# A change to a kernel

A Trainium2 kernel in raw Bass. Each change is traced through the code before it is run; then its result is given, and at the end why.

## The inputs

From the reference program:

~~~python
D_MODEL = 2048
BATCH = 1
SEQ = 256
DEPTH = 1
CTX_LEN = 256
GRID_W = 64
GLA_HEADS = 4
GLA_V_WIDTH = D_MODEL // 2
GLA_K_WIDTH = GLA_V_WIDTH // 2
GLA_HEAD_K = GLA_K_WIDTH // GLA_HEADS
GLA_HEAD_V = GLA_V_WIDTH // GLA_HEADS
GLA_GATE_RANK = 16
GLA_GATE_TEMP = 16.0
GLA_CHUNK = 64
HY_WIDTH = D_MODEL // 2
HY_EMB_DIM = 33
HY_FILTER_HIDDEN = 64
HY_N_INNER = 2
HY_FAST_DECAY = 0.3
HY_SLOW_DECAY = 1.5
HY_DECAY_TARGET = 1e-2
FFN_HIDDEN = ((8 * D_MODEL // 3 + 255) // 256) * 256
NORM_EPS = 1e-6
IN_SIZES = (GLA_K_WIDTH, GLA_K_WIDTH, GLA_V_WIDTH, GLA_GATE_RANK, GLA_GATE_RANK,
            GLA_V_WIDTH, 3 * HY_WIDTH, 2 * D_MODEL)
IN_WIDTH = sum(IN_SIZES)
IN_OFFSETS = tuple(sum(IN_SIZES[:i + 1]) for i in range(len(IN_SIZES) - 1))
CTX_COL_START = IN_SIZES[0]
CTX_COL_END = sum(IN_SIZES[:5])
kernel_name = "hybrid_gla_hyena_dit_layer"
~~~

The reference program's inputs, by name, type and shape:

~~~text
x: float32 [1, 256, 2048]
c: float32 [1, 2048]
ctx: float32 [1, 256, 2048]
c_ctx: float32 [2048]
w_ada: float32 [1, 2048, 12288]
b_ada: float32 [1, 12288]
norm_pre_mix: float32 [1, 2048]
norm_post_mix: float32 [1, 2048]
norm_pre_ffn: float32 [1, 2048]
norm_post_ffn: float32 [1, 2048]
w_in: float32 [1, 2048, 10272]
gla_wg_f: float32 [1, 16, 512]
gla_bg_f: float32 [1, 512]
gla_wg_b: float32 [1, 16, 512]
gla_bg_b: float32 [1, 512]
gla_norm: float32 [1, 256]
hy_short_w: float32 [1, 3, 3072]
hy_short_b: float32 [1, 3072]
hy_emb_w: float32 [1, 33, 64]
hy_emb_b: float32 [1, 64]
hy_mlp_w: float32 [1, 2, 64, 64]
hy_mlp_b: float32 [1, 2, 64]
hy_freq: float32 [1, 3, 64]
hy_out_w: float32 [1, 64, 2048]
hy_skip: float32 [1, 1024]
p_gla: float32 [1, 1024, 2048]
p_hy: float32 [1, 1024, 2048]
w_out: float32 [1, 2048, 2048]
ffn_gate: float32 [1, 2048, 5632]
ffn_up: float32 [1, 2048, 5632]
ffn_down: float32 [1, 5632, 2048]
~~~

## The kernel

This version passes the check below. Parts that the changes do not touch are left out, as marked.

~~~python
import math
from contextlib import ExitStack
import numpy as np
import concourse.bass as bass
from concourse import mybir
D, SEQ, CTX = 2048, 256, 256
HEADS, DK, DV, RANK = 4, 128, 256, 16
KW_, VW_ = HEADS * DK, HEADS * DV
CHUNK, TEMP = 64, 16.0
HY, EMB, HID = 1024, 33, 64
FFN = 5632
EPS = 1e-6
P = 128
KD = D // P
# ... lines 15 to 18 left out
K_ID, K_ONE, K_TRI, K_TRC, K_REL, K_FWD = 0, 128, 256, 640, 896, 1408
K_SEL = K_FWD + 1024
K_END = K_SEL + 32
def layer(nc, x, c, ctxt, c_ctx, w_ada, b_ada, n_pre_mix, n_post_mix, n_pre_ffn, n_post_ffn, w_in,
# ... lines 23 to 27 left out
    MUL, ADD, SUB = ALU.mult, ALU.add, ALU.subtract
    es = ExitStack()
    with es:
        def sem(name):
            return es.enter_context(nc.semaphore(name))
        KB = 1024
        O_RAW, O_HI, O_A2, O_ACC, O_GB = 0, 32 * KB, 48 * KB, 56 * KB, 64 * KB
        O_HX, O_RC, O_M, O_C = 72 * KB, 104 * KB, 136 * KB, 192 * KB
        O_COL = O_C + K_END * 4
# ... lines 37 to 49 left out
        acc = at("acc", O_ACC, [P, D])
        grow = at("grow", O_GB, [P, D])
# ... lines 52 to 111 left out
        pa = at("pa", O_M + 38 * KB, [P, 2, SEQ])
# ... lines 113 to 119 left out
        hf = at("hf", O_M, [P, FFN // P, SEQ])
        ft = at("ft", O_M + 44 * KB, [P, 4, 512])
# ... lines 122 to 125 left out
        col1 = at("col1", O_COL, [P, P])
        col2 = at("col2", O_COL + 512, [P, 112])
        modc = at("modc", O_COL + 960, [P, 6, KD])
# ... lines 129 to 134 left out
        ones = cp[:, K_ONE:K_ONE + P]
# ... lines 136 to 141 left out
        B_SH1, B_SC1, B_SH2, B_SC2, N_MIX, N_FFN = 32, 48, 64, 80, 96, 112
        G_NORM, SH_W, SH_B, SKIP, L_B, L_F = 0, 2, 74, 98, 106, 109
        ps = es.enter_context(nc.psum_tensor("ps", [P, 4096], f32))
        def bank(b, n=1):
            return ps[:, 512 * b:512 * (b + n)]
        def halves(b, part):
            return bank(b, 2).rearrange("p (t h n) -> p t h n", t=2, h=2)[:, :, part, :]
        kk_dram = nc.dram_tensor("kk_dram", [P, 4 * HY], f32, kind="Internal").ap()
        s_const = sem("s_const")
        s_vec = sem("s_vec")
        s_zero = sem("s_zero")
        s_x, s_ctx = sem("s_x"), sem("s_ctx")
        s_rms, s_norm = sem("s_rms"), sem("s_norm")
        s_lrw, s_tri = sem("s_lrw"), sem("s_tri")
        s_win = sem("s_win")
        ada_in = [sem(f"ada_in{i}") for i in range(3)]
        ada_mm, ada_rows = sem("ada_mm"), sem("ada_rows")
        ada_cols, ada_mod = sem("ada_cols"), sem("ada_mod")
        turned, evt_done, hx_done = sem("turned"), sem("evt_done"), sem("hx_done")
        flt_pe, flt_dve = sem("flt_pe"), sem("flt_dve")
        spec_pe, spec_act = sem("spec_pe"), sem("spec_act")
        kv_pe, kv_ev = sem("kv_pe"), sem("kv_ev")
        s_id, s_vec1 = sem("s_id"), sem("s_vec1")
        t_sem = {e: sem(f"start_{e}") for e in "pda"}
        w_in_s = [sem(f"w_in{i}") for i in range(RING)]
        hi_done, lo_done, mm_done = sem("hi_done"), sem("lo_done"), sem("mm_done")
        ev_act, ev_dve, gate_done = sem("ev_act"), sem("ev_dve"), sem("gate_done")
        x_sem = {e: sem(f"step_{e}") for e in "pda"}
        a2_in = [sem(f"a2_in{i}") for i in range(2)]
        a2_done = sem("a2_done")
        s_wgz, s_kks, s_kkl, s_inv = sem("s_wgz"), sem("s_kks"), sem("s_kkl"), sem("s_inv")
# ... lines 173 to 182 stand in the diff
        y_sq, y_row, y_sum = sem("y_sq"), sem("y_row"), sem("y_sum")
        s_out = sem("s_out")
        c_act, c_dve, c_pe = sem("c_act"), sem("c_dve"), sem("c_pe")
        NKV = 24
# ... lines 187 to 190 left out
        UNITS = [(None, "kv", u % 3, u // 3, False) for u in range(NKV)]
        UNITS += [(n, kind, i, q, q == cnt - 1) for n, (kind, i, cnt) in enumerate(GROUPS)
                  for q in range(cnt)]
        NM = len(UNITS)
        NG = FFN // 256
        NF = 8 * NG
# ... lines 197 to 210 left out
        STEPS = [("lrsum", 0, 25, "apd"), ("decay", 1, 30, "pad"), ("ctxw", 0, 32, "pad"),
                 ("ctxs", 0, 34, "pa"), ("decay", 0, 37, "pad"), ("kstate", 0, 39, "pad"),
                 ("kturn", 0, 41, "pad")]
        for h in range(HEADS):
# ... lines 215 to 226 stand in the diff
        def steps_at(u):
            return [n for n, s in enumerate(STEPS) if s[2] == u]
        def upto(table, engine, n):
            return sum(engine in s[-1] for s in table[:n + 1])
        def enter_step(eng, me, table, sems, n):
            order = table[n][-1]
            k = order.index(me)
            for e in (order[:k] if k else "pda"):
# ... lines 235 to 243 stand in the diff
        START += [("sine", i, "pda") for i in range(3)] + [("filt", 0, "pd")]
        def startno(name, i=0):
            return next(n for n, s in enumerate(START) if s[:2] == (name, i))
        NB = 8
# ... lines 248 to 268 left out
        def _(sp):
# ... lines 270 to 288 left out
            def weight_load(uu):
                if uu == 5:
                    sp.wait_ge(t_sem["p"], upto(START, "p", startno("filt")))
# ... lines 292 to 313 left out
            with sp.Fori(0, NG // 2) as it:
                for j in range(16):
                    w3 = (gate3, up3)[j // 4 % 2]
                    sp.wait_ge(mm_done, it * 16 + (NM + j - RING + 1))
                    sp.dma_start(raw[:, (NM + j) % RING, :].rearrange("p (k n) -> p k n", k=4),
                                 w3[:, 4 * (j % 4):4 * (j % 4) + 4,
                                    bass.ds(it * 512 + 256 * (j // 8), 256)]
                                 ).then_inc(w_in_s[(NM + j) % RING], 16)
            with sp.Fori(0, FFN // P // 4) as it:
                for j in range(8):
                    sp.wait_ge(mm_done, it * 8 + (NM + NF + j - RING + 1))
                    sp.dma_start(raw[:, (NM + NF + j) % RING, :],
                                 w_down[bass.ds(it * 512 + P * (j // 2), P),
                                        1024 * (j % 2):1024 * (j % 2) + 1024]
                                 ).then_inc(w_in_s[(NM + NF + j) % RING], 16)
# ... lines 329 to 335 left out
        def _(pool):
# ... lines 337 to 347 left out
            def a2_load(a):
                if a >= 2:
                    pool.wait_ge(a2_done, a - 1)
                r = a % 32
                c0 = D * A2_CHUNK[a // 32] + 1024 * (r % 2)
# ... lines 353 to 381 stand in the diff
        def _(act):
            mine = [0]
            def link(ins):
                mine[0] += 1
                ins.then_inc(c_act, 1)
                act.wait_ge(c_act, mine[0])
# ... lines 388 to 398 left out
            def start_step(name, i=0):
                enter_step(act, "a", START, t_sem, startno(name, i))
                done = t_sem["a"]
                if name == "turn":
                    act.wait_ge(s_zero, 3)
                    nc.scalar.activation(cs, col1[:, 0:2 * KD].rearrange("p (a k) -> p a k", a=2),
# ... lines 405 to 407 left out
            def square(t):
                act.wait_ge(s_ctx if t >= 2 else s_x, 16)
                link(nc.scalar.activation(junk[:], toks[:, t, :], ACT.Square,
# ... lines 411 to 475 left out
            def evac(n):
# ... lines 477 to 487 left out
                else:
# ... lines 489 to 492 left out
                    nc.scalar.activation(evc[:], halves(b, 1), ACT.Copy).then_inc(ev_act, 1)
# ... lines 494 to 498 left out
            def step(n):
                name, i, _, order = STEPS[n]
                enter_step(act, "a", STEPS, x_sem, n)
                done = x_sem["a"]
# ... lines 503 to 533 left out
                elif name == "uturn":
                    nc.scalar.activation(ut[:].rearrange("p a n -> p (a n)"), bank(0, 4), ACT.Copy
                                         ).then_inc(done, 1)
            for uu in range(NKV + 3, NM):
# ... lines 538 to 543 left out
                for n in steps_at(done):
                    if "a" in STEPS[n][3]:
# ... lines 546 to 555 left out
            for t in range(2):
# ... lines 557 to 559 left out
                if t == 0:
                    for uu in (NM, NM + 1):
                        first_high(uu)
            act.wait_ge(j_act, 3)
            nc.scalar.activation(st[:, 24:26], st[:, 22:24], ACT.Sqrt, bias=eps[:, 0:1],
                                 scale=1.0 / D).then_inc(j_act, 1)
            for uu in (NM + 2, NM + 3):
# ... lines 567 to 572 stand in the diff
                                     bias=modc[:, 5, j:j + 1], scale=modc[:, 4, j:j + 1]
                                     ).then_inc(n_act, 1)
            def high_at(base_u, j, slot, it=None, per=16):
                uu = base_u + j
                off = 0 if it is None else it * per
                use = 0 if it is None else it * (per // RING * 16)
# ... lines 579 to 582 left out
            with act.Fori(0, NG // 2) as it:
                for j in range(4, 20):
                    high_at(NM, j, j % 4, it)
                    if j in (10, 18):
                        k = (j - 10) // 8
                        act.wait_ge(mm_done, it * 16 + (NM + 8 * k + 8))
                        act.wait_ge(f_dve, it * 2 + (k + 1))
                        nc.scalar.activation(ft[:, 0].rearrange("p (t n) -> p t n", t=2),
                                             halves(4 * k, 1), ACT.Copy)
                        nc.scalar.activation(ft[:, 1].rearrange("p (t n) -> p t n", t=2),
                                             halves(4 * k + 2, 1), ACT.Copy).then_inc(f_act, 1)
                    if j in (11, 19):
                        k = (j - 11) // 8
                        act.wait_ge(f_add, it * 2 + (k + 1))
                        nc.scalar.activation(ft[:, 2], ft[:, 2], ACT.Silu).then_inc(f_silu, 1)
            def hidden_high(kt_i, slot, it=None):
                if kt_i >= 4:
                    if it is None:
                        act.wait_ge(mm_done, NM + NF + 2 * (kt_i - 3))
                    else:
                        act.wait_ge(mm_done, it * 8 + (NM + NF + 2 * (kt_i - 3)))
                src = hf[:, kt_i, :] if it is None else \
                    hf[:, bass.ds(it * 4 + kt_i, 1), :].rearrange("p a n -> p (a n)")
                nc.scalar.activation(hs[:, slot, 0:256], src, ACT.Copy).then_inc(hs_hi, 1)
            act.wait_ge(f_dve, 2)
            for k in range(2):
                hidden_high(k, k)
            for j in range(4, 8):
                if j % 2 == 0:
                    hidden_high(j // 2, j // 2)
                high_at(NM + NF, j, j % 4)
# ... lines 614 to 633 left out
        def _(dve):
            mine = [0]
            V = nc.vector
            def link(ins):
                mine[0] += 1
                ins.then_inc(c_dve, 1)
                dve.wait_ge(c_dve, mine[0])
# ... lines 641 to 643 left out
            def start_step(name, i=0):
                enter_step(dve, "d", START, t_sem, startno(name, i))
                done = t_sem["d"]
                if name == "turn":
                    if i == 0:
                        V.tensor_copy(col1[:], bank(4)[:, 0:P]).then_inc(done, 1)
# ... lines 650 to 714 left out
            def kv_evac(b, idx):
# ... lines 716 to 729 left out
                V.tensor_tensor(dst, bank(idx % 4), part, ADD).then_inc(kv_ev, 1)
# ... lines 731 to 768 left out
            def evac(n):
# ... lines 770 to 776 left out
                elif kind in ("g", "mg"):
                    if kind == "g":
                        dve.wait_ge(x_sem["p"], upto(STEPS, "p", stepno("ctxs")))
                    dst = (g if kind == "g" else mg)[:, 2 * i:2 * i + 2]
                    V.tensor_tensor(dst, halves(b, 0), evc[:], ADD).then_inc(ev_dve, 1)
                elif kind == "zh":
# ... lines 783 to 786 left out
                    for t in range(2):
                        j = 2 * i + t
                        ins = V.tensor_scalar(dst[:, t], evc[:, t], taps(1, j),
                                              col2[:, SH_B + j:SH_B + j + 1], MUL, ADD)
                    rows = lambda a, t: a[:, t].rearrange("p (r w) -> p r w", w=64)
                    link(ins)
                    for k, a, z in ((0, slice(1, 64), slice(0, 63)), (2, slice(0, 63), slice(1, 64))):
                        for t in range(2):
                            d = rows(dst, t)[:, :, a]
                            ins = V.scalar_tensor_tensor(d, rows(evc, t)[:, :, z], taps(k, 2 * i + t),
                                                         d, MUL, ADD)
                        if k == 0 or part == 2:
                            link(ins)
# ... lines 800 to 803 left out
                elif kind == "p":
                    dve.wait_ge(gate_done, 16)
                    V.tensor_tensor(pa[:], halves(b, 0), evc[:], ADD)
                    link(V.tensor_tensor(pb[:], halves(b + 2, 0), evh[:], ADD))
                    V.tensor_tensor(pa[:], pa[:], mg[:, 2 * i:2 * i + 2], MUL)
                    link(V.tensor_tensor(pb[:], pb[:], mg[:, KD + 2 * i:KD + 2 * i + 2], MUL))
                    link(V.tensor_tensor(pa[:], pa[:], pb[:], ADD))
                    link(V.tensor_copy(mer[:, 2 * i:2 * i + 2, 0:256], pa[:]))
                    V.tensor_tensor(mer[:, 2 * i:2 * i + 2, 256:512], pa[:],
                                    mer[:, 2 * i:2 * i + 2, 0:256].bitcast(f32), SUB
                                    ).then_inc(ev_dve, 1)
            def gated(i):
                dve.wait_ge(mm_done, last_unit(N_GRP["w"][i]) + 1)
                if i == 0:
                    dve.wait_ge(x_sem["d"], upto(STEPS, "d", stepno("row")))
                for t in range(2):
                    if t:
                        dve.wait_ge(w_sq, i + 1)
                    V.tensor_tensor(yt[:, t, 1024 * i:1024 * (i + 1)], bank(4 * i + 2 * t, 2),
                                    grow[:, 1024 * i:1024 * (i + 1)], MUL).then_inc(j_dve, 1)
            def a2(a):
                r = a % 32
                dve.wait_ge(a2_in[a % 2], 16 * (a // 2 + 1))
                src, dst = a2raw[:, a % 2, :], acc[:, 1024 * (r % 2):1024 * (r % 2 + 1)]
# ... lines 828 to 837 stand in the diff
                    V.scalar_tensor_tensor(dst, src, cs[:, 0, r // 2:r // 2 + 1], dst, MUL, ADD
                                           ).then_inc(a2_done, 1)
            def step(n):
                name, i, _, order = STEPS[n]
                enter_step(dve, "d", STEPS, x_sem, n)
                done = x_sem["d"]
                if name == "lrsum":
                    V.memset(lr[32:33, :], 1.0)
                    V.tensor_copy(lr[0:32, :], bank(0)[0:32, :]).then_inc(done, 1)
# ... lines 847 to 857 stand in the diff
                elif name == "row":
                    dve.wait_ge(s_row[1], 16)
                    V.tensor_tensor(grow[:], grow[:], acc[:], MUL).then_inc(done, 1)
                elif name == "decay":
# ... lines 862 to 887 left out
                elif name == "score":
                    for k in range(3):
                        for d in range(2):
# ... lines 891 to 894 left out
                            ins = V.scalar_tensor_tensor(sn[:, d, k, :], prev,
                                                         ex[:, d, ch // 2, 1, at_:at_ + 1],
                                                         ps[:, 256 * r:256 * (r + 1)], MUL, ADD)
# ... lines 898 to 906 left out
                elif name == "onorm":
# ... lines 908 to 911 left out
                    elif i == 2:
                        dve.wait_ge(done, upto(STEPS, "d", n - 1))
                        for e in range(2):
                            ins = V.tensor_tensor(o4[:, :, e, :], o4[:, :, e, :], ssq[:], MUL)
                    else:
                        dve.wait_ge(done, upto(STEPS, "d", n - 1))
# ... lines 918 to 922 left out
                elif name == "dft":
# ... lines 924 to 929 left out
                    link(V.tensor_tensor(tf[:, 3], bank(1), kr, MUL))
                    V.tensor_tensor(kr, tf[:, 0], tf[:, 1], SUB)
                    V.tensor_tensor(ki, tf[:, 2], tf[:, 3], ADD).then_inc(done, 1)
                elif name == "idft":
                    dve.wait_ge(ev_dve, N_GRP["zh"][-1] + 1)
                    for k in range(4):
                        ch = 4 * i + k
                        ins = V.scalar_tensor_tensor(yhy[:, ch, :], u_[:, ch, :],
                                                     col2[:, SKIP + ch:SKIP + ch + 1],
                                                     ps[:, 256 * k:256 * (k + 1)], MUL, ADD)
                    link(ins)
                    V.tensor_tensor(yhy[:, 4 * i:4 * i + 4], yhy[:, 4 * i:4 * i + 4],
                                    x0[:, 4 * i:4 * i + 4], MUL).then_inc(done, 1)
                elif name == "cut":
                    src, dst = ((ot, ohl), (yhy, yhl))[i]
                    link(V.tensor_copy(dst[:, :, 0:256], src[:]))
                    V.tensor_tensor(dst[:, :, 256:512], src[:], dst[:, :, 0:256].bitcast(f32), SUB
                                    ).then_inc(done, 1)
            for uu in range(NKV + 3, NM):
                unit_low(uu)
                for a in a2_at(uu):
                    a2(a)
# ... lines 952 to 957 left out
                for n in steps_at(done):
                    if "d" in STEPS[n][3]:
# ... lines 960 to 962 left out
            V.tensor_tensor(st[:, 16:18], st[:, 12:14], st[:, 14:16], ADD).then_inc(j_sum, 1)
            dve.wait_ge(j_act, 1)
            link(V.reciprocal(st[:, 20:22], st[:, 18:20]))
            dve.wait_ge(s_x1, 16)
            dve.wait_ge(j_dve, 4)
# ... lines 968 to 976 stand in the diff
                cols = slice(1024 * k, 1024 * (k + 1))
# ... lines 978 to 983 stand in the diff
                    dve.wait_ge(hi_done, NM + j // 4 + 1)
                    cut_low(NM + j // 4)
                dve.wait_ge(n_act, j + 1)
                if j == 0:
                    dve.wait_ge(mm_done, NM)
# ... lines 989 to 1022 stand in the diff
                    hf[:, bass.ds(it * 4 + kt_i, 1), :].rearrange("p a n -> p (a n)")
                V.tensor_tensor(hs[:, slot, 256:512], src, hs[:, slot, 0:256].bitcast(f32), SUB
                                ).then_inc(hs_lo, 1)
            for k in range(2):
                hidden_low(k, k)
            for j in range(4, 8):
                if j % 2 == 0:
                    hidden_low(j // 2, j // 2)
                low_at(NM + NF + j)
            with dve.Fori(0, (FFN // P - 4) // 4) as it:
                for j in range(8, 16):
                    if j % 2 == 0:
                        hidden_low(j // 2, j // 2 % 4, it)
                    low_at(NM + NF + j, it, 8)
            def scaled_row(t, half):
                cols = slice(1024 * half, 1024 * (half + 1))
                V.tensor_tensor(yo[:, t, cols], bank(4 * t + 2 * half, 2), grow[:, cols], MUL
                                ).then_inc(y_row, 1)
            def finish_tile(t):
                dve.wait_ge(y_sq, 2 * t + 2)
                V.tensor_tensor(st[:, 32 + t:33 + t], st[:, 28 + 2 * t:29 + 2 * t],
                                st[:, 29 + 2 * t:30 + 2 * t], ADD).then_inc(y_sum, 1)
                if t:
                    scaled_row(1, 1)
                dve.wait_ge(e_act, t + 1)
                link(V.reciprocal(st[:, 12 + t:13 + t], st[:, 34 + t:35 + t]))
                dve.wait_ge(y_row, 2 * t + 2)
                for half in range(2):
# ... lines 1051 to 1056 stand in the diff
            scaled_row(0, 1)
            finish_tile(0)
            dve.wait_ge(y_sq, 3)
            scaled_row(1, 0)
            finish_tile(1)
        @block.tensor
        def _(pe):
            mm, turn = nc.tensor.matmul, nc.tensor.transpose
            def start_step(name, i=0):
# ... lines 1066 to 1075 left out
                elif name == "sine":
                    w, v = (embw[:], ztile[:]) if i == 0 else (mlpw[:, i - 1, :], hdn[:, (i - 1) % 2, :])
                    mm(ps[0:HID, 2048:2304], w, v, start=True, stop=True).then_inc(done, 1)
                elif name == "filt":
                    pe.wait_ge(s_win, 32)
                    for k in range(4):
                        ins = mm(bank(k), hdn[:, 0, 0:P], outw[:, 512 * k:512 * (k + 1)], start=True,
                                 stop=True)
                    ins.then_inc(done, 1)
            def filter_part(m):
# ... lines 1086 to 1088 left out
                mm(bank(7), hdn[:, 0, P:2 * P], outw[:, c0:c0 + 512], start=True, stop=True
# ... lines 1090 to 1123 left out
            def rank_products(m):
# ... lines 1125 to 1128 left out
                for q in range(4):
                    k = 4 * m + q
                    ins = mm(bank(7)[32 * q:32 * q + 32, :].rearrange("p (t n) -> p t n", t=4),
# ... lines 1132 to 1134 left out
            def tile_products(b, uu, c0, feat, k, first, last):
                mm(bank(b), hi[:, uu % 4, c0:c0 + P], feat[:, k, :], start=first, stop=False)
                return mm(bank(b)[:, 0:256], lo[:, uu % RING, c0:c0 + P], feat[:, k, 0:256],
                          start=False, stop=last)
            def token_products(b, feat, t, k, uu, c0, first, last):
                h_, l_ = feat[:, k, P * t:P * (t + 1)], feat[:, k, 256 + P * t:256 + P * (t + 1)]
                w_h, w_l = hi[:, uu % 4, c0:c0 + 512], lo[:, uu % RING, c0:c0 + 512]
                mm(bank(b), h_, w_h, start=first, stop=False)
                mm(bank(b), h_, w_l, start=False, stop=False)
                return mm(bank(b), l_, w_h, start=False, stop=last)
# ... lines 1145 to 1156 left out
            def unit(uu):
                n, kind, i, q, _ = UNITS[uu]
                b = banks_of(n)
                if q == 0:
                    if n >= 2:
                        pe.wait_ge(ev_dve, n - 1)
                        pe.wait_ge(ev_act, n - 1)
# ... lines 1164 to 1170 stand in the diff
                        k = 4 * q + kq
                        for t in range(2):
                            ins = tile_products(b + t, uu, 256 * kq + P * t, hx, k, k == 0,
                                                k == KD - 1)
# ... lines 1175 to 1181 left out
                else:
                    if i == 0:
                        pe.wait_ge(ev_dve, N_GRP["p"][q // 2] + 1)
                    for t in range(2):
                        for s in range(2):
                            ins = token_products(b + 2 * t + s, mer, t, q, uu, 512 * s, q == 0,
                                                 q == KD - 1)
                ins.then_inc(mm_done, 1)
            def step(n):
                name, i, _, order = STEPS[n]
                enter_step(pe, "p", STEPS, x_sem, n)
                done = x_sem["p"]
                if name == "lrsum":
                    pe.wait_ge(kv_ev, 12 * NB)
# ... lines 1196 to 1205 stand in the diff
                                     stop=True)
                elif name == "decay":
                    if i:
                        pe.wait_ge(s_wgz, 64)
                    for t in range(2):
                        for d in range(2):
                            ins = mm(bank(2 * t + d), lr[:, 256 * i + P * t:256 * i + P * (t + 1)],
                                     wgz[:, 512 * d:512 * (d + 1)], start=True, stop=True)
                elif name == "ctxw":
                    pe.wait_ge(s_tri, 16)
                    for d in range(2):
                        for t in range(2):
                            far = 1 - t if (t == 0) == (d == 0) else None
                            cols = slice(512 * d, 512 * (d + 1))
                            ins = mm(bank(2 * d + t), tri[d], lac[:, t, cols], start=True,
                                     stop=far is None)
                            if far is not None:
                                ins = mm(bank(2 * d + t), tri[2], lac[:, far, cols], start=False,
                                         stop=True)
                elif name == "ctxs":
                    for d in range(2):
                        for h in range(HEADS):
                            r = 4 * d + h
                            for t in range(2):
                                ins = mm(ps[:, 256 * r:256 * (r + 1)],
# ... lines 1231 to 1233 left out
                elif name == "kstate":
                    for d in range(2):
                        for t in range(2):
                            ins = mm(bank(2 * d + t), trc[d], la[:, t, 512 * d:512 * (d + 1)],
# ... lines 1238 to 1252 left out
                elif name == "score":
                    for half in (1, 0):
# ... lines 1255 to 1263 left out
                        for d in range(2 if half else 0):
                            for t in range(2):
                                c0 = 1536 + 256 * d + P * t
                                mm(ps[:, c0:c0 + P], kh[:, d, t, :], qq[:, d, t, 0, :],
# ... lines 1268 to 1270 left out
                elif name == "mix":
                    for e in range(2):
                        for d in range(2):
                            for t in range(2):
                                mm(ps[:, 256 * e + P * t:256 * e + P * (t + 1)],
                                   vl[:, t, DV * i + P * e:DV * i + P * (e + 1)], sm[:, d, t, :],
                                   start=(e == d == t == 0), stop=False)
                        for d in range(2):
                            for ch in range(4):
# ... lines 1280 to 1283 left out
                                ins = mm(ps[:, c0:c0 + 64], s_,
# ... lines 1285 to 1288 left out
                elif name == "uturn":
# ... lines 1290 to 1294 left out
                elif name == "dft":
                    f, half = i // 2, i % 2
                    for ri in range(2):
                        for t in range(2):
                            ins = mm(bank(ri), fwd[:, t, 256 * ri + P * f:256 * ri + P * (f + 1)],
                                     ut[:, t, 512 * half:512 * (half + 1)], start=(t == 0),
                                     stop=(t == 1))
                elif name == "idft":
                    pe.wait_ge(s_inv, 16)
                    for k in range(4):
                        ch = 4 * i + k
                        for m in range(4):
                            ins = mm(ps[:, 256 * k:256 * (k + 1)],
# ... lines 1308 to 1313 stand in the diff
                return ins
            start_step("turn", 0)
            start_step("turn", 1)
            for i in range(3):
# ... lines 1318 to 1343 left out
                    if b in SPEC_AFTER and idx in SPEC_AFTER[b]:
                        spectrum(SPEC_AFTER[b][idx])
            for uu in range(NKV, NM):
                unit(uu)
# ... lines 1348 to 1363 stand in the diff
                        pe.wait_ge(n_dve, 4 * q + kq + 1)
                    for t in range(2):
                        ins = tile_products(4 * k + 2 * up + t, NM + j, 256 * kq + P * t, hx2,
                                            4 * q + kq, q == kq == 0, 4 * q + kq == KD - 1)
                ins.then_inc(mm_done, 1)
            for j in range(KD):
# ... lines 1370 to 1380 left out
                if j in (7, 11):
                    ffn_unit(j // 4 - 1)
            for j in range(2, 8):
                ffn_unit(j)
# ... lines 1385 to 1393 stand in the diff
                    pe.wait_ge(hs_lo, (kt_i + 1) if it is None else it * 4 + (kt_i + 1))
                    for half in range(2):
                        uu = NM + NF + 2 * kt_i + half
                        pe.wait_ge(lo_done, (uu + 1) if it is None else it * 8 + (uu + 1))
                        for t in range(2):
                            for s in range(2):
                                ins = token_products(4 * t + 2 * half + s, hs, t, kt_i % 4,
# ... lines 1401 to 1407 stand in the diff
            down(range(FFN // P - 4, FFN // P - 2))
            def last_products(t, half):
                for kt_i in (FFN // P - 2, FFN // P - 1):
                    pe.wait_ge(hs_lo, kt_i + 1)
                    pe.wait_ge(lo_done, NM + NF + 2 * kt_i + half + 1)
                    for s in range(2):
                        ins = token_products(4 * t + 2 * half + s, hs, t, kt_i % 4,
                                             NM + NF + 2 * kt_i + half, 512 * s, False,
# ... lines 1416 to 1422 left out
def constants():
# ... lines 1424 to 1447 left out
    tt = np.concatenate([step, np.ones(1, f)])[:, None]
# ... lines 1449 to 1489 left out
~~~

## The check

Each version is built for the chip and then run in the instruction-level simulator with its race detector on. The run must end, and the outputs must be finite and agree with the reference within bounds. A version can fail by a data race, a semaphore race, a deadlock, NaN or inf, wrong values, a read of memory that it has not written, or a refusal by the build. The simulator fills memory that was never written with NaN and refuses most reads of bytes that still belong to an earlier tile. The race detector takes semaphore waits and drains, with what follows from them, as order. Queue order serves between TensorE's matmuls and transposes, except in the row-tile case below; on another engine it does not order a compute instruction's write after an earlier compute instruction's read, whatever the distance. It also counts as data races, when nothing orders them, two engines on one PSUM bank and 32-partition quadrant, reads included; two matmuls from different row tiles of one tiling mode into one bank and quadrant; and two Pool instructions in which different Q7 cores both read or both write the same 16 partitions, the cores being counted from each operand's start partition. A wait on an engine's compute instruction covers its earlier compute instructions. Most reads of SBUF or PSUM bytes last written under another tensor's name are refused, padding included.

## Change 1, to the kernel above

~~~diff
--- before.py
+++ after.py
@@ -173,10 +173,11 @@
         s_row = [sem(f"s_row{i}") for i in range(4)]
         s_x1 = sem("s_x1")
         j_act, j_dve, j_pe = sem("j_act"), sem("j_dve"), sem("j_pe")
+        j_cols, j_mod = sem("j_cols"), sem("j_mod")
         j_sum, j_xn, w_sq = sem("j_sum"), sem("j_xn"), sem("w_sq")
         n_pe, n_act, n_dve = sem("n_pe"), sem("n_act"), sem("n_dve")
         f_act, f_add, f_up = sem("f_act"), sem("f_add"), sem("f_up")
-        f_silu, f_dve = sem("f_silu"), sem("f_dve")
+        f_silu, f_dve, s_grow = sem("f_silu"), sem("f_dve"), sem("s_grow")
         hs_hi, hs_lo = sem("hs_hi"), sem("hs_lo")
         e_act, e_dve = sem("e_act"), sem("e_dve")
         y_done = sem("y_done")
@@ -215,12 +216,11 @@
             STEPS += [("cum", h, 43 + 8 * h, "pad"), ("score", h, 46 + 8 * h, "pd"),
                       ("mix", h, 49 + 8 * h, "pa")]
         STEPS += [("sumsq", 0, 76, "pda"), ("onorm", 0, 78, "d"), ("onorm", 1, 80, "d"),
-                  ("onorm", 2, 82, "d"), ("onorm", 3, 84, "d"), ("uturn", 0, 87, "pa"),
-                  ("red", 0, 89, "pd")]
-        STEPS += [("dft", i, 93 + 5 * i, "pd") for i in range(4)]
-        STEPS += [("red", 1, 110, "pd"), ("idft", 0, 114, "pd"), ("idft", 1, 118, "pd"),
-                  ("cut", 0, 124, "d"), ("cut", 1, 130, "d"), ("red", 2, 150, "pd"),
-                  ("row", 0, 154, "d")]
+                  ("onorm", 2, 82, "d"), ("onorm", 3, 84, "d"), ("uturn", 0, 87, "pa")]
+        STEPS += [("dft", i, 93 + 5 * i, "pd") for i in range(3)]
+        STEPS += [("red", 0, 106, "pd"), ("dft", 3, 108, "pd"), ("idft", 0, 114, "pd"),
+                  ("idft", 1, 118, "pd"), ("cut", 0, 124, "d"), ("cut", 1, 130, "d"),
+                  ("red", 1, 152, "pd"), ("row", 0, 158, "d")]
         PLACE = {(0, 0): 0, (0, 2): 1, (1, 1): 2, (1, 2): 3, (0, 1): 4, (1, 0): 5}
         def stepno(name, i=0):
             return next(n for n, s in enumerate(STEPS) if s[:2] == (name, i))
@@ -235,9 +235,9 @@
                 v = upto(table, e, n if k else n - 1)
                 if v and (k or e != me):
                     eng.wait_ge(sems[e], v)
-        A2_CHUNK = [3, 4, 2, 5]
-        A2_AT = ([27 + int(1.8 * a) for a in range(32)] + [92 + int(0.5 * a) for a in range(32)]
-                 + [112 + int(1.1 * a) for a in range(32)] + [158 + int(1.95 * a) for a in range(32)])
+        A2_CHUNK = [3, 2, 4, 5]
+        A2_AT = ([27 + int(2.45 * a) for a in range(32)] + [110 + int(1.25 * a) for a in range(32)]
+                 + [162 + int(1.6 * a) for a in range(32)])
         def a2_at(u):
             return [a for a, v in enumerate(A2_AT) if v == u]
         START = [("turn", 0, "pda"), ("turn", 1, "pd")]
@@ -353,29 +353,31 @@
                 pool.dma_start(a2raw[:, a % 2, :], ada[:, r // 2, c0:c0 + 1024]
                                ).then_inc(a2_in[a % 2], 16)
             pool.wait_ge(kv_ev, 12 * NB)
-            for a in range(32):
+            for a in range(25):
                 a2_load(a)
             for e in "pda":
                 pool.wait_ge(x_sem[e], upto(STEPS, e, stepno("onorm", 3)))
             pool.wait_ge(s_kks, 16)
             pool.dma_start(kk2[:].rearrange("p a b n -> p (a b n)"), kk_dram).then_inc(s_kkl, 16)
             pool.dma_start(inv[:], k_inv.rearrange("k p n -> p k n")).then_inc(s_inv, 16)
-            for a in range(32, 64):
+            for a in range(25, 34):
                 a2_load(a)
             pool.wait_ge(x_sem["d"], upto(STEPS, "d", stepno("dft", 3)))
             pool.dma_start(grow[:], b_ada[:, 2 * D:3 * D].broadcast_to([P, D])).then_inc(s_row[0], 16)
-            for a in range(64, 96):
+            for a in range(34, 64):
                 a2_load(a)
-            pool.wait_ge(x_sem["p"], upto(STEPS, "p", stepno("red", 2)))
+            pool.wait_ge(x_sem["p"], upto(STEPS, "p", stepno("red", 1)))
             pool.dma_start(acc[:], n_post_mix.broadcast_to([P, D])).then_inc(s_row[1], 16)
-            for a in range(96, 116):
+            for a in range(64, 87):
                 a2_load(a)
             pool.wait_ge(ev_dve, N_GRP["w"][0])
             pool.dma_start(x1[:], x.rearrange("(t p) n -> p t n", p=P)).then_inc(s_x1, 16)
-            for a in range(116, 128):
+            for a in range(87, 96):
                 a2_load(a)
             pool.wait_ge(j_dve, 4)
             pool.dma_start(grow[:], b_ada[:, 5 * D:6 * D].broadcast_to([P, D])).then_inc(s_row[2], 16)
+            for a in range(96, 128):
+                a2_load(a)
             pool.wait_ge(j_pe, 1)
             pool.dma_start(acc[:], n_post_ffn.broadcast_to([P, D])).then_inc(s_row[3], 16)
         @block.scalar
@@ -567,6 +569,8 @@
                 first_high(uu)
             for j in range(KD):
                 act.wait_ge(n_pe, j + 1)
+                if j == 0:
+                    act.wait_ge(j_mod, 1)
                 if j >= 2:
                     act.wait_ge(n_dve, j - 1)
                 nc.scalar.activation(evt2[:, j % 2, :], bank(4 + j % 4)[:, 0:256], ACT.Identity,
@@ -828,10 +832,12 @@
                 if r < 2:
                     if a == 0:
                         dve.wait_ge(kv_ev, 12 * NB)
-                    elif 32 <= a < 96:
-                        dve.wait_ge(x_sem["p"], upto(STEPS, "p", stepno("red", a // 32 - 1)))
-                    elif a >= 96:
+                    elif a < 64:
+                        dve.wait_ge(x_sem["p"], upto(STEPS, "p", stepno("red", 0)))
+                    elif a < 96:
                         dve.wait_ge(x_sem["d"], upto(STEPS, "d", stepno("row")))
+                    else:
+                        dve.wait_ge(j_cols, 1)
                     V.tensor_scalar(dst, src, cs[:, 0, 0:1], None, MUL).then_inc(a2_done, 1)
                 else:
                     dve.wait_ge(a2_done, a - 1)
@@ -847,11 +853,6 @@
                 elif name == "red" and i == 0:
                     V.tensor_tensor(modc[:, 5, :], bank(0)[:, 0:KD], col1[:, B_SH2:B_SH2 + KD], ADD
                                     ).then_inc(done, 1)
-                elif name == "red" and i == 1:
-                    link(V.tensor_tensor(modc[:, 4, :], bank(0)[:, 0:KD], col1[:, B_SC2:B_SC2 + KD],
-                                         ADD))
-                    V.scalar_tensor_tensor(modc[:, 4, :], modc[:, 4, :], 1.0,
-                                           col1[:, N_FFN:N_FFN + KD], ADD, MUL).then_inc(done, 1)
                 elif name == "red":
                     dve.wait_ge(s_row[0], 16)
                     V.tensor_tensor(grow[:], bank(0, 4), grow[:], ADD).then_inc(done, 1)
@@ -968,9 +969,10 @@
             for t in range(2):
                 V.scalar_tensor_tensor(x1[:, t, :], yt[:, t, :], st[:, 20 + t:21 + t],
                                        x1[:, t, :], MUL, ADD).then_inc(j_dve, 1)
-            dve.wait_ge(j_pe, 1)
-            dve.wait_ge(s_row[2], 16)
-            V.tensor_tensor(grow[:], bank(0, 4), grow[:], ADD).then_inc(f_up, 2)
+            dve.wait_ge(j_cols, 1)
+            link(V.tensor_tensor(modc[:, 4, :], bank(0)[:, 0:KD], col1[:, B_SC2:B_SC2 + KD], ADD))
+            V.scalar_tensor_tensor(modc[:, 4, :], modc[:, 4, :], 1.0, col1[:, N_FFN:N_FFN + KD], ADD,
+                                   MUL).then_inc(j_mod, 1)
             dve.wait_ge(j_act, 4)
             link(V.reciprocal(st[:, 26:28], st[:, 24:26]))
             for k in range(2):
@@ -978,6 +980,8 @@
                 for t in range(2):
                     ins = V.tensor_scalar(xn[:, t, cols], x1[:, t, cols], st[:, 26 + t:27 + t],
                                           None, MUL)
+                    if t == k == 0:
+                        ins.then_inc(f_dve, 1)
                 ins.then_inc(j_xn, 1)
             for j in range(KD):
                 if j % 4 == 2:
@@ -989,34 +993,43 @@
                 link(V.tensor_copy(hx2[:, j, 0:256], evt2[:, j % 2, :]))
                 V.tensor_tensor(hx2[:, j, 256:512], evt2[:, j % 2, :],
                                 hx2[:, j, 0:256].bitcast(f32), SUB).then_inc(n_dve, 1)
-            dve.wait_ge(s_row[3], 16)
-            dve.wait_ge(f_up, 2)
-            V.tensor_tensor(grow[:], grow[:], acc[:], MUL).then_inc(f_dve, 1)
             def low_at(uu, it=None, per=16):
                 dve.wait_ge(hi_done, (uu + 1) if it is None else it * per + (uu + 1))
                 cut_low(uu)
-            with dve.Fori(0, NG // 2) as it:
+            def gate_up(it, j):
+                low_at(NM + j, it)
+                if j in (10, 18):
+                    k = (j - 10) // 8
+                    dve.wait_ge(f_act, it * 2 + (k + 1))
+                    V.tensor_tensor(ft[:, 2].rearrange("p (t n) -> p t n", t=2), halves(4 * k, 0),
+                                    ft[:, 0].rearrange("p (t n) -> p t n", t=2), ADD
+                                    ).then_inc(f_add, 1)
+                    V.tensor_tensor(ft[:, 3].rearrange("p (t n) -> p t n", t=2),
+                                    halves(4 * k + 2, 0),
+                                    ft[:, 1].rearrange("p (t n) -> p t n", t=2), ADD
+                                    ).then_inc(f_up, 1)
+                if j in (11, 19):
+                    k = (j - 11) // 8
+                    dve.wait_ge(f_silu, it * 2 + (k + 1))
+                    dve.wait_ge(f_up, it * 2 + (k + 1))
+                    V.tensor_tensor(hf[:, bass.ds(it * 4 + 2 * k, 2), :],
+                                    ft[:, 2].rearrange("p (t n) -> p t n", t=2),
+                                    ft[:, 3].rearrange("p (t n) -> p t n", t=2), MUL
+                                    ).then_inc(f_dve, 1)
+            for it in range(8):
                 for j in range(4, 20):
-                    low_at(NM + j, it)
-                    if j in (10, 18):
-                        k = (j - 10) // 8
-                        dve.wait_ge(f_act, it * 2 + (k + 1))
-                        V.tensor_tensor(ft[:, 2].rearrange("p (t n) -> p t n", t=2),
-                                        halves(4 * k, 0),
-                                        ft[:, 0].rearrange("p (t n) -> p t n", t=2), ADD
-                                        ).then_inc(f_add, 1)
-                        V.tensor_tensor(ft[:, 3].rearrange("p (t n) -> p t n", t=2),
-                                        halves(4 * k + 2, 0),
-                                        ft[:, 1].rearrange("p (t n) -> p t n", t=2), ADD
-                                        ).then_inc(f_up, 1)
-                    if j in (11, 19):
-                        k = (j - 11) // 8
-                        dve.wait_ge(f_silu, it * 2 + (k + 1))
-                        dve.wait_ge(f_up, it * 2 + (k + 3))
-                        V.tensor_tensor(hf[:, bass.ds(it * 4 + 2 * k, 2), :],
-                                        ft[:, 2].rearrange("p (t n) -> p t n", t=2),
-                                        ft[:, 3].rearrange("p (t n) -> p t n", t=2), MUL
-                                        ).then_inc(f_dve, 1)
+                    gate_up(it, j)
+                    if j % 4 == 1:
+                        a2(96 + 4 * it + j // 4 - 1)
+            with dve.Fori(8, NG // 2 - 1) as it:
+                for j in range(4, 20):
+                    gate_up(it, j)
+            for j in range(4, 20):
+                gate_up(NG // 2 - 1, j)
+                if j == 14:
+                    dve.wait_ge(j_pe, 1)
+                    dve.wait_ge(s_row[2], 16)
+                    V.tensor_tensor(grow[:], bank(0, 4), grow[:], ADD).then_inc(s_grow, 1)
             def hidden_low(kt_i, slot, it=None):
                 dve.wait_ge(hs_hi, (kt_i + 1) if it is None else it * 4 + (kt_i + 1))
                 src = hf[:, kt_i, :] if it is None else \
@@ -1051,6 +1064,9 @@
                     cols = slice(1024 * half, 1024 * (half + 1))
                     V.scalar_tensor_tensor(yo[:, t, cols], yo[:, t, cols], st[:, 12 + t:13 + t],
                                            x1[:, t, cols], MUL, ADD).then_inc(e_dve, 1)
+            dve.wait_ge(s_row[3], 16)
+            dve.wait_ge(s_grow, 1)
+            link(V.tensor_tensor(grow[:], grow[:], acc[:], MUL))
             dve.wait_ge(y_done, 1)
             scaled_row(0, 0)
             dve.wait_ge(y_sq, 1)
@@ -1164,7 +1180,7 @@
                     if kind == "p" and i == 0:
                         for e in "pda":
                             if e != "p":
-                                pe.wait_ge(x_sem[e], upto(STEPS, e, len(STEPS) - 1))
+                                pe.wait_ge(x_sem[e], upto(STEPS, e, stepno("red", 1)))
                 pe.wait_ge(lo_done, uu + 1)
                 if kind in ("q", "g", "zh", "mg"):
                     for kq in range(4):
@@ -1196,10 +1212,8 @@
                     ins = mm(bank(0)[0:32, :], sel, lrq[:], start=True, stop=True)
                 elif name == "red":
                     pe.wait_ge(a2_done, 32 * (i + 1))
-                    if i < 2:
-                        for j in range(KD):
-                            ins = mm(bank(0)[:, j:j + 1], acc[:, P * j:P * (j + 1)], ones[:, 0:1],
-                                     start=True, stop=True)
+                    if i == 0:
+                        ins = column_sums()
                     else:
                         for q in range(4):
                             ins = mm(bank(q), ones, acc[:, 512 * q:512 * (q + 1)], start=True,
@@ -1308,6 +1322,11 @@
                                      kk2[:, m % 2, m // 2, P * ch:P * (ch + 1)], inv[:, m, :],
                                      start=(m == 0), stop=(m == 3))
                 ins.then_inc(done, 1)
+            def column_sums():
+                for j in range(KD):
+                    ins = mm(bank(0)[:, j:j + 1], acc[:, P * j:P * (j + 1)], ones[:, 0:1],
+                             start=True, stop=True)
+                return ins
             def head_squares():
                 for e in range(2):
                     ins = mm(bank(3)[:, 0:SEQ], ones, o2[:, e, :], start=(e == 0), stop=(e == 1))
@@ -1348,16 +1367,14 @@
                 for n in steps_at(uu):
                     if "p" in STEPS[n][3]:
                         step(n)
-            pe.wait_ge(a2_done, 128)
+            pe.wait_ge(a2_done, 96)
             pe.wait_ge(ev_act, N_GRP["w"][0] + 1)
             pe.wait_ge(j_dve, 2)
-            for q in range(4):
-                ins = mm(bank(q), ones, acc[:, 512 * q:512 * (q + 1)], start=True, stop=True)
-            ins.then_inc(j_pe, 1)
+            column_sums().then_inc(j_cols, 1)
             def ffn_unit(j, it=None):
                 k, up, q = j // 8, j // 4 % 2, j % 4
-                if j % 8 == 0:
-                    pe.wait_ge(f_up, k + 1 if it is None else it * 2 + (k + 3))
+                if j % 8 == 0 and it is not None:
+                    pe.wait_ge(f_up, it * 2 + (k + 1))
                 pe.wait_ge(lo_done, NM + j + 1 if it is None else it * 16 + (NM + 16 + j + 1))
                 for kq in range(4):
                     if it is None and j < 4:
@@ -1385,9 +1402,17 @@
             pe.wait_ge(n_act, KD)
             for j in range(8, 16):
                 ffn_unit(j)
-            with pe.Fori(0, NG // 2 - 1) as it:
+            with pe.Fori(0, NG // 2 - 2) as it:
                 for j in range(16):
                     ffn_unit(j, it)
+            for j in range(16):
+                ffn_unit(j, NG // 2 - 2)
+                if j == 11:
+                    pe.wait_ge(a2_done, 128)
+                    pe.wait_ge(f_up, NG - 1)
+                    for q in range(4):
+                        ins = mm(bank(q), ones, acc[:, 512 * q:512 * (q + 1)], start=True, stop=True)
+                    ins.then_inc(j_pe, 1)
             def down(kts, it=None):
                 for kt_i in kts:
                     off = 0 if it is None else it
@@ -1401,7 +1426,8 @@
                                                      uu, 512 * s, kt_i == 0,
                                                      kt_i == FFN // P - 1)
                         ins.then_inc(mm_done, 1)
-            pe.wait_ge(f_up, NG + 2)
+            pe.wait_ge(f_up, NG)
+            pe.wait_ge(s_grow, 1)
             down(range(4))
             with pe.Fori(0, FFN // P // 4 - 2) as it:
                 down(range(4, 8), it)
~~~

### Trace

1. The diff, hunk by hunk.
 - Semaphores: j_cols, j_mod and s_grow are new.
 - STEPS: "red" drops from three to two, red 0 at 106 (after dft 2), red 1 at 152, row at 158.
 - A2_CHUNK becomes [3, 2, 4, 5]. A2_AT now has 96 entries (27 + 2.45a, 110 + 1.25a, 162 + 1.6a).
 - Pool: loads split at 25, 34, 64, 87, 96; loads 96..127 follow the second grow DMA.
 - ACT: j_mod wait at j == 0.
 - DVE: a2 guards, red branch, modc[:,4] moved after the x1 update, f_dve increment moved to xn, FFN loop split 8 + 2 + 1 with a2(96..127), the grow add at the last trip's j == 14, and the grow product before y_done.
 - PE: p wait ends at red 1; column_sums; ffn_unit waits lowered by 2; trip 9 unrolled with j_pe products after unit 11; f_up NG plus s_grow before down.

2. Chunk mapping. Chunk 3 goes to red 0, which adds B_SH2 into modc[:,5]. Chunk 2 goes to red 1, which adds b_ada[2D:3D] into grow. Chunk 4 goes to column_sums with B_SC2, then (x+1)*N_FFN. Chunk 5 goes to j_pe and b_ada[5D:6D]. Each bias matches its chunk.

3. Step timing against a2. a2(31) runs at 27+75=102, before red 0 at 106, which needs a2_done 32. a2(63) runs at 110+38=148, before 152. a2(95) runs at 162+49=211. NM is 24 kv + 34 groups of 4 + 32 + 32 = 224 if the left-out table has the sizes the widths give, so all 96 run before the PE's `a2_done, 96`.

4. Can Pool's split loads deadlock DVE? Load 25 stands behind onorm 3 (step 84); a2(25) is at 27+61=88, a gap of 4. Load 34 stands behind dft 3 (108); a2(34) is at 110+2=112, again 4. The DVE lag between uu and `done` is left out, but the earlier code needed the identical relation: load 64 behind dft 3 at 108, consumed at 112. The same loop handles both, so a gap of 4 is enough. a2(33) at 111 needs load 33, issued before the dft 3 wait. a2(32) at 110 waits for the PE's red 0 at 106, and the PE reaches that with no later DVE work. x1's load stands ahead of load 87, consumed at 198; formerly load 116 was consumed at 197. This has more room.

5. acc between chunks. a2(32), a2(33) wait for PE red 0. Pool writes n_post_mix into acc after PE red 1; row reads it at 158; a2(64) at 162 waits `x_sem["d"]` for row, so it follows the read. Row must run before uu 162: the gap of 4 is that of the old 154 and 158. Row reads grow that red 1 wrote on the same engine, with no direct own wait. The VectorE page says program order does not make that safe. Between them stand six units instead of four, and the last group end before row lies three units back in both versions (151/154, 155/158), so the hand-offs in between are at least those of before. The left-out evac lines decide their detail.

6. dft 3 after red 0. PE red 0 writes bank 0 after waiting for dft 2's DVE part. dft 3's first engine is p, and enter_step makes it wait for red 0's d, so the bank 0 read is over. idft 0 waits for dft 3's d, which covers kk2.

7. p's shorter wait. With p starting at 160, the PE waits for d and a up to red 1 only. Row touches grow and acc, not PSUM, so banks 0..3 are already free. The first gated call still waits for row.

8. column_sums. It writes bank 0 columns 0..15 after `ev_act` for w0 and j_dve 2. DVE waits j_cols, links the add, then increments j_mod. ACT's first activation waits j_mod. Does ffn_unit(0), now without an f_up wait, overwrite bank 0 before DVE has read it? Its first product waits n_dve 1; that follows n_act 1, which follows j_mod. Closed by `pe.wait_ge(n_dve, 4 * q + kq + 1)`. Units 8..15 need banks 4..7, guarded by `pe.wait_ge(n_act, KD)`.

9. f_up counts. They start at 0 now. PE second trip (it=0), k=0 waits 1: first k=0 read. it=4, k=1 waits 10: trip 4's k=1 read. it=9, k=1 waits 20: trip 9's k=1 read. DVE waits it*2+k+1 before the product: 1, 2, ..., 22. Total 22 = NG, which `pe.wait_ge(f_up, NG)` meets.

10. f_dve. One increment comes from xn t=k=0, then 22 from hf. ACT at it=0, k=0 waits 1; did the old, later increment protect ft's earlier bytes? ACT also waits mm_done NM+8, and units 0..3 waited n_dve up to 16, so all of xn and hx2 is finished. k=1 waits 2, the first hf product. Counts for hidden_high are as before.

11. FFN a2. Index 96+4*it+j//4-1 at j=5,9,13,17 gives 96..99 at it=0, 112..115 at it=4, 124..127 at it=7. a2(96) and a2(97) wait j_cols, so acc is not overwritten before the column sums read it. a2(98) waits a2_done 97, covering a2(96). Pool load 96 waits a2_done 95 and follows j_dve 4, both reached before this loop. Slots alternate a%2, each load waiting for its slot's last reader. Whether another tensor of this phase lies on a2raw or cs cannot be seen: the at() lines are left out.

12. j_pe products. PE after unit 11 of it=9 (the eleventh trip) waits a2_done 128 and f_up 21. Value 21 comes from DVE trip 10, j=10, which needs f_act 21; ACT needs mm_done of unit 7 there. None needs PE beyond unit 11. DVE then reaches j=14: hi for unit 14 needs mm_done of unit 10, already there. It waits j_pe, which PE gives. No cycle. Banks 0..3 are free of both engines after f_up 21, as f_act precedes f_up; units 12..15 write banks 6 and 7 while DVE reads 0..3. The PSUM page asks exactly for separate banks here.

13. Grow. Pool's second grow DMA follows all four gated reads (j_dve 4). DVE waits s_row[2], adds banks 0..3, increments s_grow. PE waits s_grow before down overwrites bank 0. Pool loads acc after j_pe, so the matmul reads and all a2 writes are over. The final product waits s_row[3] and s_grow 1 and is linked before scaled_row. DVE does not need PE for this link.

14. Removed waits. The removed s_row[2], j_pe waits stood before xn; `dve.wait_ge(j_act, 4)` still separates xn from the x1 update. Static loop numbers in wait_ge and bass.ds are plain integers; uu stays NM+j, and 16 units per trip preserve slots.

15. Weighing. No printed line yields a fault. The riskiest new access is the j_pe write into banks 0..3 in the middle of the last trip, closed by `pe.wait_ge(f_up, NG - 1)` on one side and s_grow on the other. What remains is a left-out overlap of a2raw or cs in the FFN phase. The forecast is a pass.

Verdict before the run: it passes the check (chance of passing: 85 in 100).

### Result

The version deadlocked.

~~~text
DeadlockException: Deadlock detected!
simulate(): machine quiescent with 47 timeline(s) still parked — deadlock:
  core 0 I-1409: parked on SemWait { wait: SyncWait { sync_type: semaphore, id: 145, ant_name: Some("step_p"), wait_mode: sem_ge_imm, wait_value: Some(2), wait_reg: None }, receive_overhead_ns: 8 }
  core 0 I-3058: parked on SemWait { wait: SyncWait { sync_type: semaphore, id: 145, ant_name: Some("step_p"), wait_mode: sem_ge_imm, wait_value: Some(25), wait_reg: None }, receive_overhead_ns: 7 }
[cut]
~~~

## Trying a fix

The printed part of the message, cut after two timelines, shows waits for `step_p` at 2 and 25. Counting "p" in STEPS, 25 is red 0. Its wait belongs to `a2` on DVE: a2(1) has r = 1, so it enters `if r < 2`, misses `a == 0` and now matches `elif a < 64`. It runs at unit 27 + int(2.45) = 29; red 0 stands at 106 and needs `a2_done` 32, which a2(1) itself holds up. DVE's low cuts stop, and the PE with them; 2 is decay 1 at unit 30, likely awaited by ACT. Formerly `32 <= a < 96` let a2(1) pass. A repair can restore the lower bound. Mending only `a < 64` would drop a2(1) into `a < 96`, then `else`, so with this repair all three branches need bounds.

~~~diff
--- before.py
+++ after.py
@@ -833,9 +833,9 @@
                     if a == 0:
                         dve.wait_ge(kv_ev, 12 * NB)
-                    elif a < 64:
+                    elif 32 <= a < 64:
                         dve.wait_ge(x_sem["p"], upto(STEPS, "p", stepno("red", 0)))
-                    elif a < 96:
+                    elif 64 <= a < 96:
                         dve.wait_ge(x_sem["d"], upto(STEPS, "d", stepno("row")))
-                    else:
+                    elif a >= 96:
                         dve.wait_ge(j_cols, 1)
                     V.tensor_scalar(dst, src, cs[:, 0, 0:1], None, MUL).then_inc(a2_done, 1)
~~~

With the bounds, a2(1) runs without a guard, as in the passing version, writing the half of `acc` that a2(0) leaves alone. The chunks starting at 32, 64 and 96 keep their guards, so `acc` stays protected. The patch adds no count. The deadlock came early and may have hidden a fault in the later loads, the FFN-phase a2 calls or the placement of `a2raw` and `cs`; the printed counts there close, so a pass is likely. Chance of passing: 84 in 100.

The patched version passed the check.

The run confirms that bounding the three arms of `a2` removes the deadlock, and that the later loads, the FFN-phase a2 calls and the `j_pe` products pass behind it; the patched version was not run on a chip. The patch cures the fault, adds no wait and gives up no part of the change. That ACT awaits decay 1 rested on left-out lines and was marked likely.

## Why change 1 failed

A wait must have its increment reachable without the work that stands behind the wait. `if r < 2` admits a = 1, and what kept it unguarded before the change was the lower bound of `elif 32 <= a < 96:`. Cyclic semaphore waits would hang a chip too (not run): the Trainium skill's page on debugging hangs lists an unsatisfiable set of semaphore waits as a cause.

The trace in hindsight. No step ran `a2(1)`. Step 3 concluded from the placements alone that all 96 calls run before the PE's `a2_done, 96`; that is false, since DVE never passes `a2(1)`. Step 1 only noted "a2 guards". Step 5 said "a2(32), a2(33) wait for PE red 0", and step 11 said "a2(96) and a2(97) wait j_cols". Both evaluated the pair of rows that `if r < 2` admits, yet the same pair was never tried for the first chunk.

The printed `elif a < 64:` together with `A2_AT` would have shown a = 1 waiting at unit 29 for a step placed at 106. Step 4 asked about deadlock only for Pool's split loads and the wait of a2(32), and step 12 only for `j_pe`; neither asked whether each DVE wait in `a2` has its increment ahead of it. Step 15's statement that no printed line yields a fault was therefore false. The access it called riskiest, the `j_pe` write into banks 0..3, passed in the patched version.

To carry over. When a condition in an `if`/`elif` chain of waits changes, evaluate the chain for every index that the enclosing condition admits, here 0, 1, 32, 33, 64, 65, 96 and 97. For each, check that the increment it waits for does not itself need that call or work that stands behind it.
